# A change to a kernel

A Trainium2 kernel in raw Bass. Each change is traced through the code before it is run; then its result is given, and at the end why.

## The inputs

From the reference program:

~~~python
D_MODEL = 1024
BATCH = 1
SEQ = 512
DEPTH = 1
HEAD_DIM = 64
FOX_HEADS = 8
SWA_Q_HEADS = 8
SWA_KV_HEADS = 2
SWA_GROUP = SWA_Q_HEADS // SWA_KV_HEADS
WINDOW = 128
Q_BLOCK = 128
ROPE_THETA = 10000.0
D_FF = -(-8 * D_MODEL // (3 * 256)) * 256
DEEPNORM_ALPHA = (2 * DEPTH) ** 0.25
DEEPNORM_BETA = (8 * DEPTH) ** -0.25
LN_EPS = 1e-5
FOX_W = FOX_HEADS * HEAD_DIM
SWA_QW = SWA_Q_HEADS * HEAD_DIM
SWA_KVW = SWA_KV_HEADS * HEAD_DIM
IN_COLS = 3 * FOX_W + FOX_HEADS + SWA_QW + 2 * SWA_KVW + 2 * D_MODEL
kernel_name = "fox_swa_sink_gated_hybrid_deepnorm"
_drawn_inputs = setup_inputs
def setup_inputs(seed: int = 0) -> dict:
    key = jax.random.key(seed)
    ks = jax.random.split(key, 16)
    L = DEPTH
    nrm = jax.random.normal
    x = nrm(ks[0], (BATCH, SEQ, D_MODEL), jnp.float32)
    col_scale = jnp.concatenate([
        jnp.ones((2 * FOX_W,), jnp.float32),
        jnp.full((FOX_W,), DEEPNORM_BETA, jnp.float32),
        jnp.ones((FOX_HEADS + SWA_QW + SWA_KVW,), jnp.float32),
        jnp.full((SWA_KVW,), DEEPNORM_BETA, jnp.float32),
        jnp.ones((2 * D_MODEL,), jnp.float32)])
    w_in = nrm(ks[1], (L, D_MODEL, IN_COLS), jnp.float32) * (D_MODEL ** -0.5) * col_scale
    b_forget = 1.0 + 0.1 * nrm(ks[2], (L, FOX_HEADS), jnp.float32)
    attn_sinks = 0.5 * nrm(ks[3], (L, SWA_Q_HEADS), jnp.float32)
    w_o_fox = nrm(ks[4], (L, FOX_W, D_MODEL), jnp.float32) * (FOX_W ** -0.5)
    w_o_swa = nrm(ks[5], (L, SWA_QW, D_MODEL), jnp.float32) * (SWA_QW ** -0.5)
    w_out = nrm(ks[6], (L, D_MODEL, D_MODEL), jnp.float32) * (D_MODEL ** -0.5) * DEEPNORM_BETA
    ln1_g = 1.0 + 0.02 * nrm(ks[7], (L, D_MODEL), jnp.float32)
    ln1_b = 0.02 * nrm(ks[8], (L, D_MODEL), jnp.float32)
    w_gate = nrm(ks[9], (L, D_MODEL, D_FF), jnp.float32) * (D_MODEL ** -0.5)
    w_up = nrm(ks[10], (L, D_MODEL, D_FF), jnp.float32) * (D_MODEL ** -0.5)
    w_down = nrm(ks[11], (L, D_FF, D_MODEL), jnp.float32) * (D_FF ** -0.5) * DEEPNORM_BETA
    ln2_g = 1.0 + 0.02 * nrm(ks[12], (L, D_MODEL), jnp.float32)
    ln2_b = 0.02 * nrm(ks[13], (L, D_MODEL), jnp.float32)
    return {"x": x, "w_in": w_in, "b_forget": b_forget, "attn_sinks": attn_sinks,
            "w_o_fox": w_o_fox, "w_o_swa": w_o_swa, "w_out": w_out,
            "ln1_g": ln1_g, "ln1_b": ln1_b, "w_gate": w_gate, "w_up": w_up,
            "w_down": w_down, "ln2_g": ln2_g, "ln2_b": ln2_b}
def setup_inputs(seed=0):
    import zlib
    import numpy as np
    out = dict(_drawn_inputs(seed))
    spreads = {}
    factors = {'b_forget': 64.0,
     'attn_sinks': 31.676,
     'ln1_g': 2.756,
     'ln1_b': 2.87,
     'ln2_g': 8.362,
     'ln2_b': 7.942}
    for name, (base, spread) in spreads.items():
        noise = np.random.default_rng([zlib.crc32(name.encode()), seed]).standard_normal(out[name].shape)
        drawn = base * np.exp(spread * noise) if base else spread * noise
        out[name] = __import__('jax').numpy.asarray(drawn.astype(out[name].dtype))
    for name, factor in factors.items():
        out[name] = (out[name] * factor).astype(out[name].dtype)
    return out
~~~

## The kernel

This version passes the check below. Parts that the changes do not touch are left out, as marked.

~~~python
from contextlib import ExitStack
import numpy as np
import concourse.bass as bass
from concourse import mybir
ALU = mybir.AluOpType
ACT = mybir.ActivationFunctionType
F32 = mybir.dt.float32
F32R = mybir.dt.float32r
BF16 = mybir.dt.bfloat16
AX_X = mybir.AxisListType.X
P = 128
SEQ = 512
D = 1024
D_FF = 2816
HD = 64
HEADS = 8
FOX_W = HEADS * HD
KV_W = 2 * HD
ALPHA = 2.0 ** 0.25
LN_EPS = 1e-5
SCALE = 1.0 / HD ** 0.5
NEG = -1.0e30
TB = SEQ // P
KC = D // P
FT = D_FF // P
# ... lines 26 to 39 left out
RAW = 2
SPL = 4
AHEAD = SPL - 1
LATE = tuple(range(N_FF, N_FF + 2 * FF_PLAIN))
LATE_STEP = N_WOUT + 1
PART = (slice(0, D // 2), slice(D // 2, D))
WOUT_TAIL = 4
PAIRS = FT // 2
PARTS = 6
A11, A21, A12, A22, D5, S6 = range(PARTS)
S7, S3 = A21, D5
W11, W12, W22, W21 = range(4)
T1, T3, T2, T4 = range(4)
BX, BY, BZ = 4, 6, 2
PRODUCTS = ((D5, True, T1, BZ, True), (A11, False, W11, BX, True), (S3, False, W22, BZ, False),
            (S6, True, T2, BX, False), (A12, False, W21, BY, True), (S7, True, T3, BX, False),
            (A22, True, T4, BX, False))
M5, M1, M3, M6, M2, M7, M4 = range(len(PRODUCTS))
ITEMS = len(PRODUCTS) * PAIRS
RING = 12
DN_RAW = 16
DN_TAIL = 4
# ... lines 62 to 68 stand in the diff
K_BANK = 7
C_BANK = 0
V_BANKS = (2, 3, 4, 7)
O_BANK = 1
WOUT_BANKS = ((6, 7), (0, 1), (2, 3), (4, 5))
FF_BANKS = ((6, 7), (0, 1))
P1, P5, P6, P2, P7, P3, P4 = range(1, 8)
SEVEN = 7
X_BANK = (2, 4)
YZ_BANK = (3, 5)
HALF = SEQ // 2
V5, V6, V7 = range(3)
RAW_A11, RAW_S1, RAW_S3, RAW_A12, RAW_A22, RAW_BLOCKS = range(6)
W_SLOT = {P1: 0, P5: 1, P6: 2, P7: 3, P2: 4, P3: 5, P4: 6}
SPLITS = ((RAW_A11, 0, 2, P5), (RAW_S1, 2, 1, P6), (RAW_S3, 3, 2, P7), (RAW_A12, 5, 2, P4))
ITEM_SLOT = (7, 0, 1, 2, 4, 3, 5, 6)
EARLY = len(ITEM_SLOT)
def unit_step(a):
    return 6 + a if a < 8 else 19 + a - 8
def units_at(n, stage):
    return [a for a in range(UNITS) if unit_step(a) + stage == n]
def proj_bank(n):
# ... lines 91 to 107 left out
def half(g):
    return slice(g * HD, (g + 1) * HD)
def bias_rows(g):
    return slice((1 - g) * HD, (1 - g) * HD + 32)
def zero_rows(g):
    return slice((1 - g) * HD + 32, (1 - g) * HD + HD)
def item_place(e):
    return ITEM_SLOT[e] if e < EARLY else e % RING
def item_ahead(e):
    if e < RING:
        return -1
    return ITEM_SLOT.index(e % RING) if e < RING + EARLY else e - RING
# ... lines 120 to 122 left out
def program(nc, xT, x, slabs, vk_slabs, gu, wdn, rope, rope_tok, sel, b_forget, sinks, ln1_g, ln1_b, ln2_g, ln2_b, out):
    ctx = ExitStack()
    with ctx:
# ... lines 126 to 128 left out
        def sem(name):
            return ctx.enter_context(nc.semaphore(name))
# ... lines 131 to 135 left out
        ah = at("ah", 0, [P, RING, 2 * P], F32R)
        al = at("al", 12, [P, RING, 2 * P], F32R)
        sh_more = at("sh_more", 48, [P, (RING - EARLY) * 512], F32R)
        sl_more = at("sl_more", 56, [P, (RING - EARLY) * 512], F32R)
# ... lines 140 to 143 left out
        ln2p = at("ln2p", 32, [P, 2, D])
# ... lines 145 to 163 left out
        res = at("res", 64, [P, TB, D])
        ln1p = at("ln1p", 80, [P, 2, D])
        parts = at("parts", 80, [P, PAIRS, PARTS * 2 * P])
# ... lines 167 to 176 left out
        late_sh = at("late_sh", 88, [P, len(LATE), D], F32R)
        late_sl = at("late_sl", 104, [P, len(LATE), D], F32R)
        late_raw = at("late_raw", 120, [P, len(LATE), D])
        hT_f = at("hT_f", 120, [P, KC, SEQ])
        raw = at("raw", 151, [P, RAW * D])
        raw_f = [at("raw_f_even", 149, [P, RAW_BLOCKS, 512]), at("raw_f_odd", 191.5, [P, RAW_BLOCKS, 512])]
        sh = at("sh", 159, [P, SPL * D + 64], F32R)
        sl = at("sl", 175.25, [P, SPL * D + 64], F32R)
# ... lines 185 to 206 left out
        rstd = at("rstd", 206.84375, [P, 2, 4])
        eps_sb = at("eps_sb", 206.90625, [P, 1])
        warm = at("warm", 206.9375, [P, 1])
        tw = nc.dram_tensor("tw", (PAIRS, 4, P, 512), F32, kind="Internal").ap()
# ... lines 211 to 224 left out
        ln2_landed = sem("ln2_landed")
# ... lines 226 to 264 left out
        probT_done = sem("probT_done")
        probT_hi = sem("probT_hi")
        probT_taken = sem("probT_taken")
        pv_done = sem("pv_done")
        o_low_done = sem("o_low_done")
        o_sum_done = sem("o_sum_done")
        o_hi = sem("o_hi")
        o_lo = sem("o_lo")
        gate_sig = sem("gate_sig")
        merge_part = sem("merge_part")
        merge_taken = sem("merge_taken")
        merge_sum = sem("merge_sum")
        merge_hi = sem("merge_hi")
        merge_lo = sem("merge_lo")
        block_done = sem("block_done")
        ln_part = sem("ln_part")
        ln_var = sem("ln_var")
        ln_root = sem("ln_root")
        ln_half = sem("ln_half")
        ln_rec = sem("ln_rec")
        ln_newton = sem("ln_newton")
        ln_rstd = sem("ln_rstd")
# ... lines 287 to 292 stand in the diff
        hT_hi = sem("hT_hi")
        hT_ready = sem("hT_ready")
        silu_done = sem("silu_done")
        hT_kept = sem("hT_kept")
        v_sum = sem("v_sum")
        v_hi_made = sem("v_hi_made")
        v_lo_made = sem("v_lo_made")
        column_landed = [sem(f"column_landed{r}") for r in range(2)]
        s1_made = sem("s1_made")
        s3w_made = sem("s3w_made")
        s2_made = sem("s2_made")
        s4_made = sem("s4_made")
        split_hi = sem("split_hi")
        split_lo = sem("split_lo")
        product_done = sem("product_done")
        x_kept = sem("x_kept")
        z_kept = sem("z_kept")
        up2_made = sem("up2_made")
        gate_made = sem("gate_made")
        ff_done = sem("ff_done")
        t_copied = sem("t_copied")
        t_first = sem("t_first")
# ... lines 315 to 324 left out
        out_landed = sem("out_landed")
        def slot(ring, n, width=D):
            start = slot_start(n)
            return ring[:, start:start + width]
        def slot_start(n):
            return 2 * D + KC // 2 * VK_W if n == N_VK[1] else n % SPL * D
        def raw_of(n):
            if n < FIRST:
                return first_raw[:, n, 0:width_of(n)]
            return raw[:, (n % RAW) * D:(n % RAW + 1) * D]
# ... lines 335 to 339 left out
        def width_of(n):
            return KC // 2 * VK_W if n in N_VK else D
        def item_part(e):
            p, i = divmod(e, PAIRS)
# ... lines 344 to 355 left out
        def _(sp):
            def load(n):
                if n < FIRST:
                    src = vk_slabs[n - N_VK[0]]
                    sp.dma_start(first_raw[:, n, 0:width_of(n)], src).then_inc(first_landed[n], 16)
                else:
                    sp.dma_start(raw[:, (n % RAW) * D:(n % RAW + 1) * D], slabs[n - 2])\
                        .then_inc(slab_landed[n % RAW], 16)
            for c in range(KC):
                sp.dma_start(x_raw[:, c, :], xT[c]).then_inc(x_landed[c], 16)
                if c in HALF_AFTER:
                    q = HALF_AFTER.index(c)
                    for n in range(2):
                        sp.dma_start(first_raw[:, n, PART[q]], slabs[n][:, PART[q]])\
                            .then_inc(part_landed[2 * n + q], 16)
            sp.dma_start(cs[:, :, :], rope).then_inc(cs_landed, 16)
            for n in range(2, FIRST + RAW):
                load(n)
                if n == 2:
                    sp.dma_start(cs_tok[:, :, :, :], rope_tok).then_inc(cs_tok_landed, 16)
            def load_ring(first, end):
                with sp.Fori(0, (end - first) // RAW) as i:
                    for r in range(RAW):
                        n = first + r
                        sp.wait_ge(lo_ready, i * RAW + ready(n) - RAW)
                        sp.dma_start(raw[:, (n % RAW) * D:(n % RAW + 1) * D],
# ... lines 382 to 384 left out
            for k in range(len(LATE)):
                n = N_FF - len(LATE) + k
                sp.wait_ge(lo_ready, ready(n) - RAW)
                load(n)
                if k == 0:
                    sp.wait_ge(slab_done, N_WOUT)
                sp.dma_start(late_raw[:, k, :], slabs[LATE[k] - 2]).then_inc(late_landed[k], 16)
            for k in range(N_SEVEN):
                if k == 0:
                    sp.wait_ge(lo_ready, N_FF)
                elif k == 1:
                    sp.wait_ge(hT_done, TB)
                else:
                    sp.wait_ge(split_lo, 4 * (k - 1))
                sp.dma_start(raw_f[k % 2][:, :, :], gu[k][:, 0:RAW_BLOCKS, :]).then_inc(column_landed[k % 2], 16)
            for e in range(ITEMS):
                p, i = divmod(e, PAIRS)
                _, summed, w, _, _ = PRODUCTS[p]
                if e == 0:
                    sp.wait_ge(t_made, 16 * PAIRS)
                    sp.wait_ge(split_lo, 4 * (N_SEVEN - 1))
                elif e == 4:
                    sp.wait_ge(split_lo, 4 * N_SEVEN)
                elif e == 8:
                    sp.wait_ge(product_done, SEVEN * N_SEVEN)
                elif e == 12:
# ... lines 411 to 423 stand in the diff
            pool.memset(ones[:, :], 1.0).then_inc(consts_made, 1)
            pool.memset(mask_b[:, :], 0.0).then_inc(consts_made, 1)
            pool.memset(stack[:, :, :], 1.0).then_inc(consts_made, 1)
            pool.wait_ge(consts_made, 4)
            pool.affine_select(out=ident[:, :], in_=ident[:, :], compare_op=ALU.not_equal, fill=1.0,
                               base=0, pattern=[[-1, P]], channel_multiplier=1).then_inc(consts_made, 1)
            pool.affine_select(out=tri[:, :], in_=ones[:, :], compare_op=ALU.is_ge, fill=0.0,
                               base=0, pattern=[[1, P]], channel_multiplier=-1).then_inc(consts_made, 1)
            pool.affine_select(out=mask_b[:, 0:P], in_=mask_b[:, 0:P], compare_op=ALU.is_gt, fill=NEG,
                               base=0, pattern=[[1, P]], channel_multiplier=-1).then_inc(consts_made, 1)
            pool.affine_select(out=mask_b[:, P:2 * P], in_=mask_b[:, P:2 * P], compare_op=ALU.is_ge, fill=NEG,
                               base=0, pattern=[[-1, P]], channel_multiplier=1).then_inc(consts_made, 1)
            pool.wait_ge(consts_made, 8)
            pool.tensor_copy(ident_b[:, :], ident[:, :]).then_inc(consts_made, 1)
            pool.memset(eps_sb[:, :], LN_EPS).then_inc(consts_made, 1)
            pool.wait_ge(x_landed[KC - 1], 16)
            pool.dma_start(sel_sb[:, :], sel).then_inc(small_landed, 16)
            pool.dma_start(bf_sb[:, :], b_forget.partition_broadcast(P)).then_inc(small_landed, 16)
            pool.dma_start(sink_sb[:, :], sinks.partition_broadcast(P)).then_inc(small_landed, 16)
            for k in range(len(N_QS)):
                pool.wait_ge(rope_rot, k + 1)
                if k == 0:
                    pool.wait_ge(cs_landed, 16)
                else:
                    pool.wait_ge(rope_sum, k)
                pool.tensor_tensor(rope3[:, :], rope2[:, :], cs[:, 1, :], ALU.mult).then_inc(rope_sin, 1)
            def flat(a):
                return a.rearrange("q (a b) n -> q a (b n)", b=2)
            def t_sums(i):
                pool.dma_start(flat(tw[i]), flat(wdn[i])).then_inc(t_copied, 16)
                pool.wait_ge(t_copied, 16 * (i + 1))
                pool.dma_start(flat(tw[i, T1:T3 + 1]), flat(wdn[i, W12:W22 + 1]), accum_op=ALU.add,
                               max_dma_last_dim=4096).then_inc(t_first, 16)
                pool.wait_ge(t_first, 16 * (i + 1))
                pool.dma_start(flat(tw[i, T2:T2 + 1]), flat(tw[i, T1:T1 + 1]), accum_op=ALU.add,
                               max_dma_last_dim=4096).then_inc(t_second, 16)
                pool.wait_ge(t_second, 16 * (i + 1))
                pool.dma_start(flat(tw[i, T4:T4 + 1]), flat(tw[i, T2:T2 + 1]), accum_op=ALU.add,
                               max_dma_last_dim=4096).then_inc(t_made, 16)
            T_FIRST = 7
            pool.wait_ge(slab_done, N_QF)
            for i in range(T_FIRST):
                t_sums(i)
            pool.wait_ge(pv_done, UNITS)
            pool.dma_start(res[:, :, :], x.rearrange("(t p) d -> p t d", p=P)).then_inc(res_landed, 16)
            pool.dma_start(ln1p[:, 0, :], ln1_g.partition_broadcast(P)).then_inc(res_landed, 16)
# ... lines 470 to 482 stand in the diff
            pool.dma_start(ln2p[:, 1, :], ln2_b.partition_broadcast(P)).then_inc(ln2_landed, 16)
            def part(i, k):
                return parts[:, i, k * 2 * P:(k + 1) * 2 * P]
            pool.wait_ge(part_made, 3 * PAIRS)
# ... lines 487 to 495 stand in the diff
                if n < FIRST:
                    act.wait_ge(first_landed[n], 16)
                else:
                    act.wait_ge(slab_landed[n % RAW], landed_count(n))
                    act.wait_ge(slab_done, n - SPL + 1)
                act.activation(slot(sh, n, width_of(n)), raw_of(n), ACT.Copy).then_inc(hi_ready, 1)
            def late_slab_hi(k):
                act.wait_ge(late_landed[k], 16)
                act.activation(late_sh[:, k, :], late_raw[:, k, :], ACT.Copy).then_inc(late_hi, 1)
            def rope_rotate(n, k):
                b = proj_bank(n)
                act.wait_ge(slab_done, n + 1)
                act.wait_ge(rope_cos, k + 1)
                if k:
                    act.wait_ge(rope_sin, k)
                else:
                    act.wait_ge(x_lo, KC)
                for q in range(4):
                    last = act.activation(rope2[32 * (q ^ 1):32 * (q ^ 1) + 32, :], ps[32 * q:32 * q + 32, b, :],
                                          ACT.Copy, scale=SCALE)
                last.then_inc(rope_rot, 1)
            def rope_split(n, k):
                act.wait_ge(rope_sum, k + 1)
                for g in range(2):
                    last = act.activation(q_s[half(g), 2 * k + g, :], rope1[k % 2][half(g), :], ACT.Copy)
                last.then_inc(rope_hi, 1)
            def keys_hi():
                act.wait_ge(kT_done, 1)
                for g in range(2):
                    for dst in range(2):
                        last = act.activation(kh_s[half(dst), g, :], ps[half(g), K_BANK, :], ACT.Copy)
                last.then_inc(kT_hi, 1)
            def take(n):
                b = proj_bank(n)
                if n == N_VK[1]:
                    act.wait_ge(slab_done, n + 1)
                    act.wait_ge(k_part, 2)
                    act.activation(v_s[:, :, :, 0:HD],
                                   ps[:, VK_BANKS, 0:KV_W].rearrange("p t (g d) -> p t g d", g=2),
                                   ACT.Copy).then_inc(vs_hi, 1)
                elif N_QF <= n < N_KF:
                    act.wait_ge(slab_done, n + 1)
                    for g in range(2):
                        last = act.activation(q_f[half(g), 2 * (n - N_QF) + g, :], ps[half(g), b, :], ACT.Copy,
                                              scale=SCALE)
                    last.then_inc(qk_hi, 1)
                elif N_KF <= n < N_V:
                    act.wait_ge(slab_done, n + 1)
                    for g in range(2):
                        for dst in range(2):
                            last = act.activation(kh_f[half(dst), 2 * (n - N_KF) + g, :], ps[half(g), b, :], ACT.Copy)
                    last.then_inc(qk_hi, 1)
                elif n == N_G - 1:
                    act.wait_ge(slab_done, n + 1)
                    for t in range(TB):
                        act.activation(v_f[:, t, :, 0:HD], ps[:, V_BANKS[t], :].rearrange("p (h d) -> p h d", d=HD),
                                       ACT.Copy).then_inc(v_hi, 1)
                elif N_G <= n < N_WO:
                    act.wait_ge(slab_done, n + 1)
                    m, w = (n - N_G) // 2, (n - N_G) % 2
                    act.activation(gates[:, m, w, :], ps[:, b, :], ACT.Copy).then_inc(gate_taken, 1)
# ... lines 557 to 571 left out
            def augment(a):
# ... lines 573 to 579 left out
                act.activation(q_aug[half(g), g, :], q_f[half(g), a - 8, :].bitcast(F32), ACT.Copy)
                act.activation(k_aug[half(g), g, :], kl_f[half(g), j, :].bitcast(F32), ACT.Copy).then_inc(aug_ready, 1)
            def take_probT(a):
                act.wait_ge(probT_done, a + 1)
                if a >= 1:
                    act.wait_ge(pv_done, a)
                for k, (bank, w) in enumerate(pt_parts(a)):
                    act.activation(pth[:, 512 * k:512 * k + w], ps[:, bank, 0:w], ACT.Copy).then_inc(probT_hi, 1)
            def take_o_low(a):
                j, g = unit_place(a)
                act.wait_ge(pv_done, a + 1)
                if a >= 1:
                    act.wait_ge(o_sum_done, a)
                act.activation(o_low[half(g), :], ps[half(1), O_BANK, :], ACT.Copy).then_inc(o_low_done, 1)
            def take_o(a):
                j, g = unit_place(a)
                act.wait_ge(o_sum_done, a + 1)
                act.activation((o_s if a < 8 else o_f)[half(g), j, 0, :], o_sum[half(g), :], ACT.Copy)\
                    .then_inc(o_hi, 1)
            def rstd_root(k):
                act.wait_ge(ln_var, k + 1)
                if k == 0:
                    act.wait_ge(consts_made, 10)
                act.activation(rstd[:, k % 2, 1:2], mv[:, k % 2, 1:2], ACT.Sqrt, bias=eps_sb[:, :]).then_inc(ln_root, 1)
            def scale_right(k):
                r = res[:, k % TB, D // 2:D]
# ... lines 606 to 611 stand in the diff
                    src = ps[:, WOUT_BANKS[t][q], :].rearrange("p (c k) -> p c k", c=4)
                    act.activation(hTh[:, 4 * q:4 * q + 4, t * P:(t + 1) * P], src, ACT.Copy)\
                        .then_inc(hT_hi, 1)
            def part_of_slab_hi(n, q):
                act.wait_ge(part_landed[2 * n + q], 16)
                act.activation(slot(sh, n)[:, PART[q]], raw_of(n)[:, PART[q]], ACT.Copy)\
                    .then_inc(hi_ready if q else part_hi, 1)
            for c in range(KC):
                act.wait_ge(x_landed[c], 16)
                act.activation(xh[:, c, :], x_raw[:, c, :], ACT.Copy).then_inc(x_hi, 1)
                if c in HALF_AFTER:
                    for n in range(2):
                        part_of_slab_hi(n, HALF_AFTER.index(c))
            for n in range(2, AHEAD + 1):
                slab_hi(n)
            def exp_table():
                act.activation(warm[:, :], eps_sb[:, :], ACT.Exp)
            act.wait_ge(consts_made, 10)
            exp_table()
            for n in range(1, N_WOUT + KC - WOUT_TAIL + 1):
                if n == N_QS[-2] + 1:
                    keys_hi()
# ... lines 634 to 656 left out
                if n == N_V:
                    act.wait_ge(fg_dve, 3)
                    act.activation(fg[:, 2, :], fg[:, 1, :], ACT.Exp, scale=-1.0).then_inc(fg_act, 1)
# ... lines 660 to 665 left out
                if N_WO < n <= N_WOUT:
                    m = n - 1 - N_WO
                    act.wait_ge(merge_sum, m + 1)
                    act.activation(mh[:, m, :], mg[:, m % 2, :], ACT.Copy).then_inc(merge_hi, 1)
            def keep_h(t, q):
                act.wait_ge(hT_ready, t + 1)
                src = ps[:, WOUT_BANKS[t][q], :].rearrange("p (c k) -> p c k", c=4)
                act.activation(hT_f[:, 4 * q:4 * q + 4, t * P:(t + 1) * P], src, ACT.Copy).then_inc(hT_kept, 1)
# ... lines 674 to 680 left out
            def v_hi_of(j, src, dst):
                act.wait_ge(v_sum, j)
                act.activation(dst, src, ACT.Copy).then_inc(v_hi_made, 1)
            def column_hi(k, u):
# ... lines 685 to 695 left out
                act.activation(sh[:, 512 * at_slot:512 * (at_slot + blocks)],
                               raw_f[k % 2][:, first:first + blocks, :].rearrange("p b n -> p (b n)"), ACT.Copy)\
                    .then_inc(split_hi, 1)
            def keep_x(k, q):
# ... lines 700 to 702 left out
                act.activation(sg[:, k % 2, q * HALF:(q + 1) * HALF], ps[:, X_BANK[k % 2], 0:HALF], ACT.Copy)\
                    .then_inc(x_kept, 1)
            def keep_z(k):
# ... lines 706 to 708 left out
                act.activation(zt[:, k % 2, :], ps[:, YZ_BANK[k % 2], HALF:SEQ], ACT.Copy).then_inc(z_kept, 1)
            def item_split(e):
                p, i = divmod(e, PAIRS)
                if p == M5:
                    act.wait_ge(part_made, 3 * i + 1)
                if e == M1 * PAIRS:
                    act.wait_ge(part_made, 3 * PAIRS)
                if p == M3:
# ... lines 717 to 721 left out
                elif e < RING:
                    act.wait_ge(product_done, SEVEN * N_SEVEN)
                else:
                    act.wait_ge(item_done, max(item_ahead(e), e - RING) + 1)
                act.activation(ah[:, e % RING, :], item_part(e), ACT.Copy)
                act.wait_ge(item_landed[e % DN_RAW], 16 * (e // DN_RAW + 1))
                act.activation(item_slot(sh, e), item_raw(e), ACT.Copy).then_inc(item_hi, 1)
            for k in range(2):
                rstd_root(k)
                scale_right(k)
# ... lines 732 to 735 left out
            scale_right(2)
# ... lines 737 to 757 left out
                if k:
                    column_hi(k, 3)
                keep_x(k, 0)
                keep_z(k)
                if k == 0:
                    column_hi(k, 3)
                column_hi(k + 1, 0)
                keep_x(k, 1)
                column_hi(k + 1, 1)
                column_hi(k + 1, 2)
                silu(k + FF_PLAIN)
            k = N_SEVEN - 1
            column_hi(k, 3)
            keep_x(k, 0)
            keep_z(k)
            item_split(0)
            keep_x(k, 1)
            for e in range(1, 6):
                item_split(e)
            silu(FT - 1)
            item_split(6)
            item_split(7)
# ... lines 780 to 789 stand in the diff
            def slab_lo(n):
                dve.wait_ge(hi_ready, ready(n))
                w = width_of(n)
                dve.tensor_tensor(slot(sl, n, w), raw_of(n), slot(sh, n, w).bitcast(F32),
                                  ALU.subtract).then_inc(lo_ready, 1)
            def late_slab_lo(k):
                dve.wait_ge(late_hi, k + 1)
                low(late_sl[:, k, :], late_raw[:, k, :], late_sh[:, k, :]).then_inc(late_lo, 1)
            def low(dst, src, hi):
                return dve.tensor_tensor(dst, src, hi.bitcast(F32), ALU.subtract)
            def rope_cosine(n, k):
                dve.wait_ge(slab_done, n + 1)
                if k == 0:
                    dve.wait_ge(cs_landed, 16)
                if k >= 2:
                    dve.wait_ge(rope_done, k - 1)
                dve.scalar_tensor_tensor(out=rope1[k % 2][:, :], in0=ps[:, proj_bank(n), :],
                                         scalar=SCALE, in1=cs[:, 0, :],
                                         op0=ALU.mult, op1=ALU.mult).then_inc(rope_cos, 1)
            def rope_add(k):
                dve.wait_ge(rope_sin, k + 1)
                dve.wait_ge(rope_cos, k + 1)
                dve.tensor_tensor(rope1[k % 2][:, :], rope1[k % 2][:, :], rope3[:, :], ALU.add).then_inc(rope_sum, 1)
# ... lines 813 to 819 left out
            def rotate_keys():
# ... lines 821 to 828 left out
                for h in range(2):
                    dve.tensor_tensor(k_rot[:, :, :, h, :], k_rot[:, :, :, h, :], k_sin[:, :, :, h, :],
                                      ALU.add if h else ALU.subtract).then_inc(k_rotated, 1)
# ... lines 832 to 865 left out
            def forget_logits():
# ... lines 867 to 870 left out
                fg_step(dve.tensor_tensor(fg[:, 0, :].rearrange("p (t h) -> p t h", t=TB), logit, bf, ALU.add))
            def forget_gate():
# ... lines 873 to 876 left out
                fg_step(dve.tensor_scalar(u, e, 1.0, None, ALU.add))
                fg_step(dve.tensor_scalar(um, u, -1.0, None, ALU.add))
# ... lines 879 to 887 left out
                for t in range(2, TB):
                    fg_step(dve.tensor_tensor(before[:, t * w:(t + 1) * w], before[:, (t - 1) * w:t * w],
                                              lf[:, (t - 1) * w:t * w], ALU.add))
# ... lines 891 to 935 left out
            def normalise(a):
                b = a % 2
                dve.wait_ge(exp_done, a + 1)
                if a < 8:
                    dve.tensor_tensor(den[:, b, :], den[:, b, :], esink[:, b, :], ALU.add).then_inc(den_part, 1)
# ... lines 941 to 952 left out
            def sum_o(a):
# ... lines 954 to 957 left out
                dve.tensor_tensor(o_sum[half(g), :], ps[half(0), O_BANK, :], o_low[half(g), :], ALU.add)\
# ... lines 959 to 965 left out
            def merge(m):
# ... lines 967 to 977 left out
                dve.tensor_tensor(mg[:, m % 2, :], mt1[:, :], mt2[:, :], ALU.add).then_inc(merge_sum, 1)
# ... lines 979 to 984 left out
                ins.then_inc(ln_part, 1)
                steps[0] += 1
                return steps[0]
            def columns(q):
                return slice(512 * q, 512 * q + 512)
            def residual(t, q):
                if q == 0 and t == 0:
                    dve.wait_ge(res_landed, 48)
                if q == 0 and t >= 2:
                    dve.wait_ge(ln_right, t - 1)
                if t == TB - 1:
                    dve.wait_ge(slab_done, N_FF)
                else:
                    dve.wait_ge(block_done, 2 * t + q + 1)
                r = res[:, t, columns(q)]
                return signal(dve.scalar_tensor_tensor(out=r, in0=r, scalar=ALPHA, in1=ps[:, WOUT_BANKS[t][q], :],
                                                       op0=ALU.mult, op1=ALU.add))
            def statistics(k, q, after):
                dve.wait_ge(ln_part, after)
                return signal(dve.bn_stats(stats[:, k % 2, 6 * q:6 * q + 6], res[:, k % TB, columns(q)]))
            def variance(k, after):
                dve.wait_ge(ln_part, after)
# ... lines 1007 to 1013 stand in the diff
                dve.tensor_scalar(rstd[:, s, 0:1], mv[:, s, 1:2], LN_EPS, -0.5, ALU.add, ALU.mult).then_inc(ln_half, 1)
            def root_step(k):
                v, root, r, y = (rstd[:, k % 2, q:q + 1] for q in range(4))
                dve.wait_ge(ln_root, k + 1)
                dve.reciprocal(r, root).then_inc(ln_rec, 1)
                dve.wait_ge(ln_rec, k + 1)
                dve.wait_ge(ln_half, k + 1)
                dve.tensor_scalar(y, r, v, r, ALU.mult, ALU.mult).then_inc(ln_newton, 1)
            def root_end(k):
                _, _, r, y = (rstd[:, k % 2, q:q + 1] for q in range(4))
                dve.wait_ge(ln_newton, k + 1)
                dve.tensor_scalar(y, y, 1.5, r, ALU.add, ALU.mult).then_inc(ln_rstd, 1)
            def centre(k, q):
                gamma = (ln1p, ln2p)[k // TB]
                if k == TB:
                    dve.wait_ge(ln2_landed, 32)
                r = res[:, k % TB, columns(q)]
                dve.scalar_tensor_tensor(out=r, in0=r, scalar=mv[:, k % 2, 0:1], in1=gamma[:, 0, columns(q)],
                                         op0=ALU.subtract, op1=ALU.mult).then_inc(ln_centred if q else ln_centred_l, 1)
            def centre_both(k):
                root_start(k)
                centre(k, 0)
                root_step(k)
                centre(k, 1)
                root_end(k)
            def scale(k, q):
                beta = (ln1p, ln2p)[k // TB]
# ... lines 1041 to 1047 stand in the diff
            def scale_both(k):
                scale(k, 0)
                if k not in RIGHT_BY_POOL:
                    scale(k, 1)
            def to_variance(t):
                first, second = residual(t, 0), residual(t, 1)
                statistics(t, 0, first)
                variance(t, statistics(t, 1, second))
            def h_lo(t):
                tok = slice(t * P, (t + 1) * P)
                for q in range(2):
                    dve.wait_ge(hT_hi, 2 * t + q + 1)
                    src = ps[:, WOUT_BANKS[t][q], :].rearrange("p (c q) -> p c q", c=4)
                    last = low(hTl[:, 4 * q:4 * q + 4, tok], src, hTh[:, 4 * q:4 * q + 4, tok])
                last.then_inc(hT_ready, 1)
            def part_of_slab_lo(n, q):
                dve.wait_ge(hi_ready if q else part_hi, n + 1)
                low(slot(sl, n)[:, PART[q]], raw_of(n)[:, PART[q]], slot(sh, n)[:, PART[q]])\
                    .then_inc(lo_ready if q else part_lo, 1)
            for c in range(KC):
                dve.wait_ge(x_hi, c + 1)
                dve.tensor_tensor(xl[:, c, :], x_raw[:, c, :], xh[:, c, :].bitcast(F32), ALU.subtract)\
# ... lines 1070 to 1124 left out
            for t in range(2):
                to_variance(t)
                centre_both(t)
                scale_both(t)
# ... lines 1129 to 1132 left out
            scale_both(2)
            to_variance(3)
            centre_both(3)
            scale_both(3)
# ... lines 1137 to 1157 left out
            def column_lo(k, u):
                first, at_slot, blocks, _ = SPLITS[u]
                dve.wait_ge(split_hi, 4 * k + u + 1)
                cols = slice(512 * at_slot, 512 * (at_slot + blocks))
                low(sl[:, cols], raw_f[k % 2][:, first:first + blocks, :].rearrange("p b n -> p (b n)"), sh[:, cols])\
                    .then_inc(split_lo, 1)
            def s1_s3(k):
                r = raw_f[k % 2]
                dve.wait_ge(column_landed[k % 2], 16 * (k // 2 + 1))
                dve.tensor_tensor(r[:, RAW_S1, :], r[:, RAW_S1, :], r[:, RAW_S3, :], ALU.add).then_inc(s1_made, 1)
                dve.wait_ge(s1_made, k + 1)
                dve.tensor_tensor(r[:, RAW_S3, :], r[:, RAW_A11, :], r[:, RAW_S3, :], ALU.add).then_inc(s3w_made, 1)
            def s2(k):
                r = raw_f[k % 2]
                dve.wait_ge(split_lo, 4 * k + 1)
                dve.tensor_tensor(r[:, RAW_S1, :], r[:, RAW_S1, :], r[:, RAW_A11, :], ALU.add).then_inc(s2_made, 1)
            def s4(k):
# ... lines 1175 to 1177 left out
                dve.tensor_tensor(r[:, RAW_A12, :], r[:, RAW_S1, :], r[:, RAW_A12, :], ALU.add).then_inc(s4_made, 1)
            def up_right(k):
# ... lines 1180 to 1183 left out
                dve.tensor_tensor(up2[:, k % 2, :], zt[:, k % 2, :], ps[:, X_BANK[k % 2], 0:HALF], ALU.add)\
                    .then_inc(up2_made, 1)
            def gate(k):
                dve.wait_ge(product_done, SEVEN * k + P3)
                dve.wait_ge(x_kept, 2 * k + 2)
                dve.tensor_tensor(sg[:, k % 2, :], sg[:, k % 2, :], ps[:, YZ_BANK[k % 2], :], ALU.add)\
# ... lines 1190 to 1212 left out
            def item_low(e):
# ... lines 1214 to 1218 left out
                low(al[:, e % RING, :], item_part(e), ah[:, e % RING, :])
                low(item_slot(sl, e), item_raw(e), item_slot(sh, e)).then_inc(item_ready, 1)
            def into_residual(t, q, bank, sign, before):
                if before:
                    dve.wait_ge(bank_taken, before)
                else:
                    dve.wait_ge((ln_left, ln_right)[q], t + 1)
                r = res[:, t, columns(q)]
# ... lines 1227 to 1232 left out
            def take_bank(p, b):
                if p == M5:
                    into_residual(2 + b, 1, BZ + b, ALU.add, 0)
                elif p == M1:
                    into_residual(b, 0, BX + b, ALU.add, 0)
                elif p == M3:
                    into_residual(b, 1, BZ + b, ALU.add, 0)
                elif p == M6:
                    into_residual(b, 1, BX + b, ALU.subtract, 5 + b)
                elif p == M2:
                    into_residual(b, 0, BY + b, ALU.add, 3 + b)
                elif p == M7:
                    into_residual(2 + b, 1, BX + b, ALU.subtract, 1 + b)
                else:
                    into_residual(2 + b, 0, BX + b, ALU.add, 0)
            def take_product(p):
                dve.wait_ge(item_done, PAIRS * (p + 1))
                for b in range(2):
                    take_bank(p, b)
            def taken_statistics(k, q, n):
                dve.wait_ge(bank_taken, n)
                return signal(dve.bn_stats(stats[:, k % 2, 6 * q:6 * q + 6], res[:, k % TB, columns(q)]))
# ... lines 1255 to 1288 left out
            hidden_sums(PAIRS - 2)
            for e in range(2):
                item_low(e)
            up_right(k)
            item_low(2)
            item_low(3)
            gate(k)
            item_low(4)
            item_low(5)
            hidden(FT - 1)
            hidden_sums(PAIRS - 1)
            item_low(6)
            item_low(7)
            for e in range(EARLY, ITEMS):
                item_low(e)
                if e <= M7 * PAIRS + RING - 2 and e % PAIRS == RING - 2 and e > PAIRS:
                    take_product(e // PAIRS - 1)
                if e == M4 * PAIRS + DN_TAIL + 3:
                    dve.wait_ge(block0_done, 1)
                    take_bank(M7, 0)
                    dve.wait_ge(item_done, PAIRS * (M7 + 1))
                    take_bank(M7, 1)
# ... lines 1311 to 1317 stand in the diff
                    elif step == 1:
                        root_start(k)
                        centre(k, 0)
                    elif step == 2:
# ... lines 1322 to 1335 stand in the diff
            variance(k, taken_statistics(k, 0, 14))
            centre_both(k)
            scale_both(k)
        @block.tensor
        def _(pe):
            def mm3(dst, lh, ll, rh, rl, start, stop):
                pe.matmul(dst, lh, rh, start=start, stop=False)
                pe.matmul(dst, ll, rh, start=False, stop=False)
                return pe.matmul(dst, lh, rl, start=False, stop=stop)
            def cut(n, a, b):
                if n in LATE:
                    return late_sh[:, n - LATE[0], a:b], late_sl[:, n - LATE[0], a:b]
                s = slot_start(n)
                return sh[:, s + a:s + b], sl[:, s + a:s + b]
            def scores(a):
                u = a % 8
                j, g = unit_place(a)
                regions = score_regions(a)
                q, kh = (q_s[:, u, :], kh_s[:, g, :]) if a < 8 else (q_f[:, u, :], kh_f[:, u, :])
                qh, kl = (q[half(g), :], kl_s[half(g), :]) if a < 8 else (q_aug[:, g, :], k_aug[:, g, :])
                if a == 0:
                    pe.wait_ge(vs_taken, 1)
# ... lines 1358 to 1370 left out
                for i, (bank, col, w, k0, _) in enumerate(regions):
                    pe.matmul(ps[:, bank, col:col + w], q[:, i * P:(i + 1) * P], kh[:, k0 * P:k0 * P + w],
                              start=bank not in seen, stop=False, skip_group_check=True)
                    seen.add(bank)
# ... lines 1375 to 1453 left out
            def slab(n, between):
# ... lines 1455 to 1458 left out
                if n in N_VK:
                    for t in range(TB):
                        dst = ps[:, VK_BANKS.start + t, 0:VK_W]
                        for i in range(KC // 2):
                            c = KC // 2 * (n - N_VK[0]) + i
                            tok = slice(t * P, (t + 1) * P)
                            last = mm3(dst, xh[:, c, tok], xl[:, c, tok], *cut(n, i * VK_W, (i + 1) * VK_W),
                                       start=(c == 0), stop=(c == KC - 1))
                elif N_V <= n < N_G:
                    for t in range(TB):
                        if t == 1:
                            between()
                        for i in range(2):
                            c = 2 * (n - N_V) + i
                            tok = slice(t * P, (t + 1) * P)
# ... lines 1474 to 1565 left out
            def turn_h(t):
                pe.wait_ge(ln_left, t + 1)
                pe.wait_ge(ln_right, t + 1)
                for c in range(KC):
                    last = pe.transpose(ps[:, WOUT_BANKS[t][c // 4], (c % 4) * P:(c % 4 + 1) * P],
                                        res[:, t, c * P:(c + 1) * P], ident[:, :])
# ... lines 1572 to 1588 left out
            for r in range(4):
                pe.wait_ge(late_lo, r + 1)
                pe.wait_ge(hT_kept, r + 1)
                ff_slab(N_FF + r, r // 2, r % 2, slice(0, 2 * P), False)
# ... lines 1593 to 1597 left out
            for r in range(4):
                ff_slab(N_FF + r, r // 2, r % 2, slice(2 * P, SEQ), True)
            left, right = slice(0, HALF), slice(HALF, SEQ)
            upper, lower = slice(0, KC // 2), slice(KC // 2, KC)
            def product(p, bank, cols, bh, bl, start):
                for c in range(KC // 2):
                    w = slice(W_SLOT[p] * 512 + c * P, W_SLOT[p] * 512 + (c + 1) * P)
                    dst = ps[:, bank, cols]
# ... lines 1606 to 1641 left out
            def item(p, i, b):
                e = p * PAIRS + i
                _, _, _, bank, first = PRODUCTS[p]
                dst = ps[:, bank + b, :]
                tok = slice(b * P, (b + 1) * P)
                lh, ll = ah[:, e % RING, tok], al[:, e % RING, tok]
                rh, rl = item_slot(sh, e), item_slot(sl, e)
                start, stop = first and i == 0, i == PAIRS - 1
                if b == 0:
                    pe.wait_ge(item_ready, e + 1)
                if i == 0:
# ... lines 1653 to 1656 left out
                    elif p == M3:
# ... lines 1658 to 1662 left out
                    elif p == M7:
# ... lines 1664 to 1671 left out
                elif i == PAIRS - 1 and p in (M7, M4):
# ... lines 1673 to 1677 left out
            for p in range(M7):
                for i in range(PAIRS):
                    items_by_block(p, i, i + 1)
            for i in range(PAIRS - DN_TAIL):
                items_by_block(M7, i, i + 1)
            items_by_block(M7, PAIRS - DN_TAIL, PAIRS)
            items_by_block(M4, 0, DN_TAIL)
            items_by_block(M4, DN_TAIL, PAIRS)
# ... lines 1686 to 1699 left out
def lay_out_slabs(w_in, w_o_fox, w_o_swa, w_out, w_gate, w_up, w_down):
    cols = np.cumsum([FOX_W, FOX_W, FOX_W, HEADS, FOX_W, KV_W, KV_W, D, D])
    qf, kf, vf, fl, qs, ks, vs, gf, gs = np.split(w_in, cols[:-1], axis=1)
    def by_columns(w):
        n = w.shape[1] // P
        return w.reshape(KC, P, n, P).transpose(2, 1, 0, 3).reshape(n, P, D)
    qs = qs.reshape(D, 2, 4, HD).transpose(0, 2, 1, 3).reshape(D, FOX_W)
    os_ = w_o_swa.reshape(2, 4, HD, D).transpose(1, 0, 2, 3).reshape(FOX_W, D)
    qs = by_columns(qs)
    v = vf.reshape(4, 2, P, FOX_W).transpose(0, 2, 1, 3).reshape(4, P, D)
    gates = np.stack([by_columns(gf), by_columns(gs)], axis=1).reshape(16, P, D)
    wo = by_columns(np.concatenate([w_o_fox, os_]))
    ff = np.stack([by_columns(w_gate), by_columns(w_up)], axis=1).reshape(2 * FT, P, D)
    slabs = np.concatenate([qs, by_columns(qf), by_columns(kf), v, gates, wo,
                            w_out.reshape(KC, P, D), ff[0:2 * FF_PLAIN]])
# ... lines 1715 to 1719 left out
    halves = w_down.reshape(PAIRS, 2, P, 2, 512)
    wdn = np.stack([halves[:, 0, :, 0], halves[:, 0, :, 1], halves[:, 1, :, 1], halves[:, 1, :, 0]], axis=1)
    return tuple(np.ascontiguousarray(a) for a in (slabs, vk, gu, wdn))
def kernel(**inputs):
# ... lines 1724 to 1747 left out
    out = nc.dram_tensor("out_0", (SEQ, D), F32, kind="ExternalOutput").ap()
    program(nc, *args, out)
    r = run_bass_kernel_spmd(nc, [{f"in_{k}": v for k, v in arrays.items()}], core_ids=[0])
    return r.results[0]["out_0"].reshape(1, SEQ, D)
~~~

## The check

Each version is built for the chip and then run in the instruction-level simulator with its race detector on. The run must end, and the outputs must be finite and agree with the reference within bounds. A version can fail by a data race, a semaphore race, a deadlock, NaN or inf, wrong values, a read of memory that it has not written, or a refusal by the build. The simulator fills memory that was never written with NaN and refuses most reads of bytes that still belong to an earlier tile. The race detector takes semaphore waits and drains, with what follows from them, as order. Queue order serves between TensorE's matmuls and transposes, except in the row-tile case below; on another engine it does not order a compute instruction's write after an earlier compute instruction's read, whatever the distance. It also counts as data races, when nothing orders them, two engines on one PSUM bank and 32-partition quadrant, reads included; two matmuls from different row tiles of one tiling mode into one bank and quadrant; and two Pool instructions in which different Q7 cores both read or both write the same 16 partitions, the cores being counted from each operand's start partition. A wait on an engine's compute instruction covers its earlier compute instructions. Most reads of SBUF or PSUM bytes last written under another tensor's name are refused, padding included.

## Change 1, to the kernel above

~~~diff
--- before.py
+++ after.py
@@ -62,7 +62,8 @@
 UNITS = 16
 N_CUM = 16
 LAST_LN = 2 * TB - 1
-RIGHT_BY_POOL = (0, 1, 2, LAST_LN - 1)
+RIGHT_BY_POOL = (0, 1, 2)
+ADDED = TB - 1
 WARM_UP = 9
 ROPE_BANKS = (7, 0, 6, 5)
 VK_BANKS = slice(1, 5)
@@ -287,6 +288,8 @@
         ln_centred_l = sem("ln_centred_l")
         ln_centred = sem("ln_centred")
         ln_scaled = sem("ln_scaled")
+        ln_block = sem("ln_block")
+        beta_out = sem("beta_out")
         ln_left = sem("ln_left")
         ln_right = sem("ln_right")
         hT_done = sem("hT_done")
@@ -411,13 +414,17 @@
                     sp.wait_ge(ff_done, FT)
                 if e >= DN_RAW:
                     sp.wait_ge(item_ready, e - DN_RAW + 1)
+                if e == M3 * PAIRS:
+                    sp.wait_ge(ln2_landed, 32)
+                if M3 * PAIRS <= e < M3 * PAIRS + ADDED:
+                    t = e - M3 * PAIRS
+                    sp.dma_start(out[t * P:(t + 1) * P, :], ln2p[:, 1, :]).then_inc(beta_out, 16)
                 sp.dma_start(item_raw(e), (tw if summed else wdn)[i, w]).then_inc(item_landed[e % DN_RAW], 16)
-            for t in range(TB):
-                for q in range(2):
-                    sp.wait_ge((ln_left, ln_right)[q], TB + t + 1)
-                    cols = slice(512 * q, 512 * q + 512)
-                    sp.dma_start(out[t * P:(t + 1) * P, cols], res[:, t, cols]).then_inc(out_landed, 16)
-            sp.wait_ge(out_landed, 16 * 2 * TB)
+            for q in range(2):
+                sp.wait_ge((ln_left, ln_right)[q], TB + 1)
+                cols = slice(512 * q, 512 * q + 512)
+                sp.dma_start(out[ADDED * P:TB * P, cols], res[:, ADDED, cols]).then_inc(out_landed, 16)
+            sp.wait_ge(out_landed, 16 * (ADDED + 2))
         @block.gpsimd
         def _(pool):
             pool.memset(ident[:, :], 0.0).then_inc(consts_made, 1)
@@ -470,13 +477,13 @@
             pool.dma_start(ln1p[:, 1, :], ln1_b.partition_broadcast(P)).then_inc(res_landed, 16)
             def right_half(k):
                 r = res[:, k % TB, D // 2:D]
-                b = (ln1p, ln2p)[k // TB][:, 1, D // 2:D]
+                b = ln1p[:, 1, D // 2:D]
                 pool.wait_ge(ln_scaled, RIGHT_BY_POOL.index(k) + 1)
                 pool.tensor_tensor(r, r, b, ALU.add).then_inc(ln_right, 1)
             pool.wait_ge(res_landed, 48)
             for i in range(T_FIRST, PAIRS):
                 t_sums(i)
-            for k in RIGHT_BY_POOL[:-1]:
+            for k in RIGHT_BY_POOL:
                 right_half(k)
             pool.wait_ge(product_done, SEVEN * N_SEVEN)
             pool.dma_start(ln2p[:, 0, :], ln2_g.partition_broadcast(P)).then_inc(ln2_landed, 16)
@@ -487,9 +494,10 @@
             for i in range(PAIRS):
                 pool.wait_ge(item_ready, M5 * PAIRS + i + 1)
                 pool.tensor_tensor(part(i, S3), part(i, S6), part(i, A12), ALU.add).then_inc(s3_made, 1)
-            pool.wait_ge(ln2_landed, 32)
-            pool.wait_ge(ln_right, RIGHT_BY_POOL[-1])
-            right_half(RIGHT_BY_POOL[-1])
+            pool.wait_ge(beta_out, 16 * ADDED)
+            for t in range(ADDED):
+                pool.wait_ge(ln_block, t + 1)
+                pool.dma_start(out[t * P:(t + 1) * P, :], res[:, t, :], accum_op=ALU.add).then_inc(out_landed, 16)
         @block.scalar
         def _(act):
             def slab_hi(n):
@@ -606,6 +614,12 @@
                 act.wait_ge(ln_centred, k + 1)
                 act.wait_ge(ln_rstd, k + 1)
                 act.activation(r, r, ACT.Copy, scale=rstd[:, k % 2, 3:4]).then_inc(ln_scaled, 1)
+            def scale_block(k):
+                act.wait_ge(ln_centred_l, k + 1)
+                act.wait_ge(ln_centred, k + 1)
+                act.wait_ge(ln_rstd, k + 1)
+                act.activation(res[:, k % TB, :], res[:, k % TB, :], ACT.Copy, scale=rstd[:, k % 2, 3:4])\
+                    .then_inc(ln_block, 1)
             def h_hi(t):
                 act.wait_ge(hT_done, t + 1)
                 for q in range(2):
@@ -780,10 +794,12 @@
             for e in range(EARLY, ITEMS):
                 item_split(e)
                 for k in (TB, TB + 1):
-                    if e == M7 * PAIRS + RING + 5 * (k - TB):
+                    if e == M7 * PAIRS + RING + 3 * (k - TB):
                         rstd_root(k)
+                    elif e == M7 * PAIRS + RING + 3 * (k - TB) + 3:
+                        scale_block(k)
             rstd_root(LAST_LN - 1)
-            scale_right(LAST_LN - 1)
+            scale_block(LAST_LN - 1)
             rstd_root(LAST_LN)
         @block.vector
         def _(dve):
@@ -1007,7 +1023,9 @@
                 dve.bn_aggr(mv[:, k % 2, :], stats[:, k % 2, :]).then_inc(ln_var, 1)
             def root_start(k):
                 s = k % 2
-                if k >= 2:
+                if k >= TB + 2:
+                    dve.wait_ge(ln_block, k - TB - 1)
+                elif k >= 2:
                     dve.wait_ge(ln_left, k - 1)
                     dve.wait_ge(ln_right, k - 1)
                 dve.wait_ge(ln_var, k + 1)
@@ -1041,7 +1059,7 @@
                 dve.wait_ge(ln_centred if q else ln_centred_l, k + 1)
                 dve.wait_ge(ln_rstd, k + 1)
                 if q:
-                    dve.wait_ge(ln_right, k)
+                    dve.wait_ge(ln_right, min(k, TB))
                 r = res[:, k % TB, columns(q)]
                 dve.scalar_tensor_tensor(out=r, in0=r, scalar=rstd[:, k % 2, 3:4], in1=beta[:, 1, columns(q)],
                                          op0=ALU.mult, op1=ALU.add).then_inc(ln_right if q else ln_left, 1)
@@ -1311,7 +1329,7 @@
                     for k in (TB + 2, TB + 3):
                         taken_statistics(k, 1, 9 + k - TB)
                 for k in (TB, TB + 1):
-                    step = e - (M7 * PAIRS + RING - 1) - 5 * (k - TB)
+                    step = e - (M7 * PAIRS + RING - 1) - 3 * (k - TB)
                     if step == 0:
                         taken_statistics(k, 0, 9 + k - TB)
                         variance(k, taken_statistics(k, 1, 7 + k - TB))
@@ -1322,14 +1340,11 @@
                         root_step(k)
                         centre(k, 1)
                         root_end(k)
-                    elif step in (3, 4):
-                        scale(k, step - 3)
             k = TB + 2
             dve.wait_ge(block0_done, 2)
             take_bank(M4, 0)
             variance(k, taken_statistics(k, 0, 13))
             centre_both(k)
-            scale_both(k)
             k = LAST_LN
             dve.wait_ge(item_done, ITEMS)
             take_bank(M4, 1)
~~~

### Trace

**Step 1, the hunks in order.**
- Constants: `RIGHT_BY_POOL` becomes `(0, 1, 2)` and `ADDED = TB - 1` = 3.
- Two new semaphores, `ln_block` and `beta_out`.
- SP: at e = 22, 23, 24 (`M3 * PAIRS` = 2·11) it stores `ln2p[:, 1, :]` into `out` rows 0..383. The tail stores only block 3, in two halves, and waits `out_landed` at 16·5 = 80.
- Pool: `right_half` uses only `ln1p` and runs for k = 0, 1, 2. At the end come three accumulating DMAs from `res[:, t, :]` into `out`.
- ACT: new `scale_block(k)`, at spacing 3 for k = 4, 5 and in the tail for k = 6.
- DVE: `root_start` waits `ln_block` for k ≥ 6. `scale` waits `ln_right` at `min(k, TB)`. The step spacing is 3, and the scales of k = 4, 5, 6 are gone.

**Step 2, arithmetic of the split result.** Does block t still end as centred·gamma·rstd + beta? `centre` makes (r − mean)·gamma in place, and `scale_block` multiplies by `rstd[:, k % 2, 3:4]`. Pool adds that onto rows already holding beta. For k = 4, 5, 6, k % TB is 0, 1, 2, matching t = 0, 1, 2. Block 3 keeps `scale` with beta on DVE. The values are right if the order holds.

**Step 3, beta stores.** Who writes `ln2p[:, 1, :]` before SP reads it? Pool issues the gamma and beta DMAs, each `.then_inc(ln2_landed, 16)`, and SP waits 32 at e = 22, so both have fully landed. Can that wait hang? Ahead of those DMAs Pool waits `product_done` at `SEVEN * N_SEVEN`, the value SP itself passed at e = 8. Its earlier work (t_sums, `right_half` 0..2) needs nothing from items 22 onward. The wait ends.

**Step 4, overwrite then accumulate in DRAM.** The Trainium skill's DMA page warns that nothing holds the bytes between an accumulate's read and its write, so the earlier DMA's full count must be awaited. Pool does `pool.wait_ge(beta_out, 16 * ADDED)` = 48, and exactly three stores add 16 each. Sharing one semaphore is harmless here because only the total is awaited. The three accumulates touch rows 0–127, 128–255 and 256–383; SP's tail writes 384–511. No bytes overlap.

**Step 5, legality of the accumulate.** The skill ties DMA accumulation to the GpSimd queue, and this is on `pool`. Source and destination are both fp32 [128, 1024], with contiguous 4 KiB rows and each element named once. `t_sums` uses larger pieces with a `max_dma_last_dim` cap; a row of 1024 elements is below the 2048-element CCE limit. Legal.

**Step 6, does the source survive and is it ready?** `ln_block` is incremented by one activation over the whole 1024-wide block, in order k = 4, 5, 6. Pool waits 1, 2, 3. ACT is the sole incrementer, and nothing printed writes `res[:, 0:3, :]` afterwards.

**Step 7, ACT and DVE interleave.** M7 = 5, so M7·11 + 12 = 67. ACT runs `rstd_root(4)` after `item_split(67)`, then `scale_block(4)` and `rstd_root(5)` after split 70, then `scale_block(5)` after split 73. ITEMS = 77, so all are reached.
DVE base is 66. For k = 4: e = 66 statistics and variance, 67 `root_start` and left centre, 68 root step, right centre and root end. For k = 5: 69, 70, 71.
- `rstd_root(4)` needs `ln_var` 5, made at DVE e = 66, which needs only split 66.
- `scale_block(4)` needs `ln_rstd` 5 from DVE 68, which needs splits to 68 and `ln_root` 5, both before it on ACT.
- `rstd_root(5)` needs DVE 69; DVE 71 needs split 71 and `ln_root` 6; `scale_block(5)` at 73 needs DVE 71.
No cycle arises.

**Step 8, are the sums complete earlier?** k = 5 statistics moved from e = 71 to 69. `take_product` runs at e = 21, 32, 43, 54, 65, giving `bank_taken` 10 after M2. Blocks 0 and 1 need 9 and 10 on the left, 7 and 8 on the right. All are taken by 65.

**Step 9, waits lost with the removed scales.** `scale(4, q)` and `scale(5, q)` made DVE wait `ln_centred_l`, `ln_centred` and `ln_rstd`. Who now orders the write of `mv[:, 0]` by `variance(6)` after the DVE reads in `centre(4, *)`? `variance` waits `ln_part` of a later statistic on the same engine, and a wait on a compute instruction covers that engine's earlier compute instructions. ACT's read of `mv` in `rstd_root(4)` is covered by `dve.wait_ge(ln_root, k + 1)` in `root_step(4)`. Slot 1 follows the same way with k = 5 and 7.
For `stats`, k = 6, 7 write their second halves at e = 73; `root_start(4)` and `root_start(5)` waited `ln_var` 5 and 6 at e = 67 and 70, after the `bn_aggr` reads. Covered.

**Step 10, `rstd` slots.** `root_step(6)` overwrites `rstd[:, 0, 3:4]`, which ACT reads in `scale_block(4)`. `root_start(6)` waits `ln_block` 6 − 4 − 1 = 1, that very instruction; k = 7 waits 2. The reads in `root_end(4)` are covered too, since `scale_block` waited `ln_rstd`. For k = 4, 5 the old branch asks `ln_left` and `ln_right` for 3 and 4, which the first layer norm supplies. `rstd_root(6)` writes the root after `ln_var` 7, a DVE instruction later than the reciprocal of k = 4.

**Step 11, `ln_left` and `ln_right` totals.** Layer norm 1 gives `ln_left` 4, and `ln_right` 3 from Pool plus 1 from DVE. `scale(7, 1)` waits min(7, 4) = 4, then makes 5; `scale(7, 0)` makes `ln_left` 5. SP waits TB + 1 = 5 on each. For k = 3 the wait stays 3. `into_residual` and `turn_h` ask at most 4. Counts agree.

**Step 12, tail.** ACT runs `rstd_root(6)`, `scale_block(6)`, `rstd_root(7)`. DVE runs `centre_both(6)`, whose waits are met by ACT's earlier work, then k = 7. `scale_block(6)` waits both centre counts at 7 and `ln_rstd` 7, all from `centre_both(6)`. `out_landed` receives 3·16 from Pool and 2·16 from SP, 80, so SP's last wait covers every store to `out`. `ln_scaled` now gets 3 increments, and `right_half` asks 1, 2, 3.

**Step 13, operands and unseen limits.** `scale_block` is a Copy with a [P, 1] scale, the form `scale_right` already has, doubled in width within one block. Two semaphores are added; the full count lies partly in left-out lines and cannot be formed.

**Step 14, weighing.** No fault was found. The riskiest new access is the accumulate onto `out` after another queue's store of beta, closed by `pool.wait_ge(beta_out, 16 * ADDED)`. Next is the reuse of `rstd` by k = 6 and 7, closed by `dve.wait_ge(ln_block, k - TB - 1)`. The forecast is that this version passes, with the remaining doubt on a data race in the left-out lines.

Verdict before the run: it passes the check (chance of passing: 87 in 100).

### Result

The version failed with a semaphore race.

~~~text
SemaphoreRace: SP (I-382) increments semaphore 246:out_landed from 48 to 64 and is not ordered after Pool (I-7105)'s wait for it >= 48, which can be met by Pool (I-539) (incremented it to 16), Pool (I-541) (incremented it to 32), Pool (I-543) (incremented it to 48) and also by Pool (I-541) (incremented it to 32), Pool (I-543) (incremented it to 48) and this update: on hardware the wait may pass after either.
~~~

## Trying a fix

Pool's three accumulates (I-539, I-541, I-543) raise `out_landed` to 16, 32 and 48, and Pool's I-7105 waits for 48. SP's I-382, one of the two block 3 stores, adds 16 to the same semaphore. Nothing orders that store after the wait or the accumulates, so two accumulates plus it also make 48. The wait is on no printed line; its number suggests a closing wait for Pool's own DMAs, likely added at the block's end. The change set this off with `.then_inc(out_landed, 16)` on the accumulates. Step 12 checked only SP's total of 80. Pool's DMAs need a count of their own, with SP waiting for both totals. Delaying SP's stores would serialise independent work. Elsewhere in print, `beta_out` has SP alone and `ln2_landed` Pool alone.

~~~diff
--- before.py
+++ after.py
@@ -291,4 +291,5 @@
         ln_block = sem("ln_block")
         beta_out = sem("beta_out")
+        sum_out = sem("sum_out")
         ln_left = sem("ln_left")
         ln_right = sem("ln_right")
@@ -425,5 +426,6 @@
                 cols = slice(512 * q, 512 * q + 512)
                 sp.dma_start(out[ADDED * P:TB * P, cols], res[:, ADDED, cols]).then_inc(out_landed, 16)
-            sp.wait_ge(out_landed, 16 * (ADDED + 2))
+            sp.wait_ge(out_landed, 16 * 2)
+            sp.wait_ge(sum_out, 16 * ADDED)
         @block.gpsimd
         def _(pool):
@@ -498,5 +500,5 @@
             for t in range(ADDED):
                 pool.wait_ge(ln_block, t + 1)
-                pool.dma_start(out[t * P:(t + 1) * P, :], res[:, t, :], accum_op=ALU.add).then_inc(out_landed, 16)
+                pool.dma_start(out[t * P:(t + 1) * P, :], res[:, t, :], accum_op=ALU.add).then_inc(sum_out, 16)
         @block.scalar
         def _(act):
~~~

Only Pool raises `sum_out`, to 48, and only SP raises `out_landed`, to 32, so a wait for either total needs every increment of one queue. SP still ends after all five stores. One semaphore is added; the message numbers `out_landed` 246, which suggests room below 256, though left-out lines may claim more. A hidden data race behind the first message is the larger remaining doubt; a pass is likely. Chance of passing: 88 in 100.

The patched version passed the check.

The run confirms that separate counts end the semaphore race, that no second fault showed behind it, and that the extra semaphore fits; the patched version was not run on a chip. The patch cures the fault: each wait counts one queue's increments. It gives up one semaphore and no overlap or part of the change. That I-7105 is a closing wait is a guess, since no printed line shows it, and the pass does not prove it.

## Why change 1 failed

Among DMA increments, one that a wait does not count is safe only if it is ordered after that wait or after the increments it counts; the rule is the checker's, and the skill's DMA page gives the same arithmetic for DMAs in flight on one semaphore. Before the change SP alone incremented `out_landed` and awaited its full total.

On a chip Pool's wait could pass early, but SP's still demanded all five transfers: no printed line shows damage; not run.

The trace in hindsight. Step 12 stopped too early, at a true statement: "`out_landed` receives 3·16 from Pool and 2·16 from SP, 80, so SP's last wait covers every store to `out`". The sum is right, and that wait is unambiguous because it needs every increment. The unchecked assumption was that the printed waits are the only ones on the semaphore. Step 4 asked about sharing for `beta_out`, where one queue increments and the full total is awaited. The same question was never put to `out_landed`, which two queues increment.

The printed code showed the hazard, though not the wait that met it: SP's half stores are gated by `ln_left` and `ln_right`, Pool's adds by `ln_block`, and neither queue awaits the other's increments of `out_landed` before it issues. A wait there for less than the full total can be met by a mixture. The patched version removes the mixture without needing to know where the wait stands.

Step 14 placed the remaining doubt on a data race in left-out lines and did not mention a semaphore race. The counts in steps 7, 8, 10 and 11 hold on recount.

To carry over. When several increments can be in flight on one semaphore, as when a change moves some DMAs to another queue but keeps their completion semaphore, check every wait for less than the total. A wait for the full total is sound. A wait for a share of such DMA increments, possibly one that no source line shows, can be met by a mixture unless each increment it does not count is ordered after the wait or after the increments it counts.
